# A change to a kernel

A Trainium2 kernel in Tile. Each change is traced through the code before it is run; then its result is given, and at the end why.

## The inputs

From the reference program:

~~~python
D_MODEL = 2048
BATCH = 1
SEQ = 256
DEPTH = 1
N_HEADS_A = 16
D_LAT = 256
D_HEAD_A = 128
D_ATTN = N_HEADS_A * D_HEAD_A
N_HEADS_IDX = 16
D_IDX = 64
TOPK_MAX = 256
Q_BLOCK = 128
D_RNN = 2048
N_BLK_RNN = 16
D_BLK_RNN = D_RNN // N_BLK_RNN
CONV_W = 4
LRU_C = 8.0
N_BUCKETS = 32
MAX_DIST = 128
ALPHA = (2 * DEPTH) ** 0.25
BETA = (8 * DEPTH) ** -0.25
LN_EPS = 1e-5
IN_SIZES = (N_HEADS_A * D_LAT, D_LAT, D_ATTN, N_HEADS_IDX * D_IDX, D_IDX, N_HEADS_IDX,
            D_RNN, D_RNN, D_MODEL, D_MODEL)
D_IN = sum(IN_SIZES)
SPLIT_POINTS = tuple(int(v) for v in np.cumsum(IN_SIZES)[:-1])
kernel_name = "hybrid_dsa_rglru_gated_deepnorm"
_drawn_inputs = setup_inputs
def setup_inputs(seed: int = 0) -> dict:
    key = jax.random.key(seed)
    ks = jax.random.split(key, 18)
    f32 = jnp.float32
    nrm = lambda k, shape, s: jax.random.normal(k, shape, f32) * s
    u = jax.random.uniform(ks[9], (DEPTH, D_RNN), f32, 0.9, 0.999)
    p = u ** (1.0 / LRU_C)
    lru_lambda = jnp.log(p) - jnp.log1p(-p)
    return {
        "x": jax.random.normal(ks[0], (BATCH, SEQ, D_MODEL), f32),
        "w_in": nrm(ks[1], (DEPTH, D_MODEL, D_IN), D_MODEL ** -0.5),
        "kv_norm_g": 1.0 + nrm(ks[2], (DEPTH, D_LAT), 0.02),
        "w_uv": nrm(ks[3], (DEPTH, N_HEADS_A, D_LAT, D_HEAD_A), D_LAT ** -0.5),
        "w_branch_a": nrm(ks[4], (DEPTH, D_ATTN, D_MODEL), BETA * D_ATTN ** -0.5),
        "conv_w": nrm(ks[5], (DEPTH, CONV_W, D_RNN), CONV_W ** -0.5),
        "conv_b": nrm(ks[6], (DEPTH, D_RNN), 0.02),
        "w_gate_a": nrm(ks[7], (DEPTH, N_BLK_RNN, D_BLK_RNN, D_BLK_RNN), D_BLK_RNN ** -0.5),
        "b_gate_a": nrm(ks[8], (DEPTH, D_RNN), 0.02),
        "w_gate_x": nrm(ks[10], (DEPTH, N_BLK_RNN, D_BLK_RNN, D_BLK_RNN), D_BLK_RNN ** -0.5),
        "b_gate_x": nrm(ks[11], (DEPTH, D_RNN), 0.02),
        "lru_lambda": lru_lambda,
        "w_branch_b": nrm(ks[12], (DEPTH, D_RNN, D_MODEL), BETA * D_RNN ** -0.5),
        "rel_bias": nrm(ks[13], (N_BUCKETS, N_HEADS_A), 0.5),
        "w_out": nrm(ks[14], (DEPTH, D_MODEL, D_MODEL), BETA * D_MODEL ** -0.5),
        "ln_g": 1.0 + nrm(ks[15], (DEPTH, D_MODEL), 0.02),
        "ln_b": nrm(ks[16], (DEPTH, D_MODEL), 0.02),
    }
def setup_inputs(seed=0):
    import zlib
    import numpy as np
    out = dict(_drawn_inputs(seed))
    spreads = {}
    factors = {'kv_norm_g': 8.0,
     'conv_b': 59.504,
     'w_gate_a': 32.112,
     'b_gate_a': 64.0,
     'b_gate_x': 64.0,
     'lru_lambda': 29.464,
     'rel_bias': 6.067,
     'ln_g': 7.535,
     'ln_b': 7.967,
     'w_gate_x': 8.0}
    for name, (base, spread) in spreads.items():
        noise = np.random.default_rng([zlib.crc32(name.encode()), seed]).standard_normal(out[name].shape)
        drawn = base * np.exp(spread * noise) if base else spread * noise
        out[name] = __import__('jax').numpy.asarray(drawn.astype(out[name].dtype))
    for name, factor in factors.items():
        out[name] = (out[name] * factor).astype(out[name].dtype)
    return out
~~~

## The kernel

This version passes the check below. Parts that the changes do not touch are left out, as marked.

~~~python
import math
from contextlib import ExitStack
import numpy as np
import concourse.bass as bass
import concourse.tile as tile
from concourse import mybir
from concourse._compat import with_exitstack
from concourse.masks import make_identity
F32 = mybir.dt.float32
F32R = mybir.dt.float32r
AF = mybir.ActivationFunctionType
OP = mybir.AluOpType
PSUM = bass.MemoryType.PSUM
DRAM = bass.MemoryType.DRAM
P = 128
T = 256
DM = 2048
KT = DM // P
# ... lines 19 to 27 left out
O_Q = 0
O_C = O_Q + NH * DL
O_AG = O_C + DL
O_QI = O_AG + DM
O_KI = O_QI + NI * DI
O_WI = O_KI + DI
O_XR = O_WI + NI
O_RG = O_XR + DM
O_GA = O_RG + DM
O_GB = O_GA + DM
A_K = DL + NI
A_Q = A_K + DI
NA = A_Q + 4 * P
VL = 512
HG = 4
SLAB = HG * VL
CHUNKS = ("ga", "ba", "gb", "bb")
def col_jobs():
# ... lines 46 to 60 stand in the diff
def layer(ctx, tc, ar, out):
    nc = tc.nc
    jobs = col_jobs()
    at, end = {}, 0
    for job in jobs:
        at[job] = end
        end += ticks(job)
    def pool(name, side=None, **kw):
        return tc.tile_pool(name=name, bufs=1, side=side, **kw)
    const = ctx.enter_context(pool("const"))
    wpool = ctx.enter_context(pool("wpool"))
    big = ctx.enter_context(pool("big"))
    ev = ctx.enter_context(pool("ev"))
    psum = ctx.enter_context(tc.tile_pool(name="psum", bufs=1, space=PSUM))
    dram = ctx.enter_context(tc.tile_pool(name="dram", bufs=1, space=DRAM))
    ctx.enter_context(tc.manual_schedule())
    def f(ap):
        return ap.bitcast(F32)
    def hi_of(hi, src):
# ... lines 80 to 95 stand in the diff
    def tick(t):
        for gen in agenda.pop(t, []):
            try:
                wait = next(gen)
            except StopIteration:
                continue
            spawn(t + (wait or 1), gen)
    zero = const.tile([P, P], mybir.dt.bfloat16, name="zero")
    nc.vector.memset(zero, 0.0)
    one = const.tile([P, 1], F32, name="one")
    nc.vector.memset(one, 1.0)
    nc.scalar.activation(one, one, AF.Copy)
    eps = const.tile([P, 1], F32, name="eps")
    nc.vector.memset(eps, EPS)
# ... lines 110 to 116 stand in the diff
    c8 = const.tile([P, 16], F32, name="c8")
    nc8 = const.tile([P, 16], F32, name="nc8")
    xs = big.tile([P, KT, 2 * T], F32R, name="xs")
    dv = dram.tile([NH, VL], F32, name="dv")
    dz = [dram.tile([P, HG, VL], F32, name=f"dz{g}") for g in range(NH // HG)]
    tiles = [job for job in jobs if job[0] not in CHUNKS]
    halves, where = [], {}
    for job in jobs:
        if job[0] == "q" and job[1] % 8 == 6:
            where["uv", job[1] // 8] = len(halves)
            halves.append(("wuv", job[1] // 8, 0))
        for pc in range(8 if job[0] in CHUNKS else 2):
            step = seven(job) and (seven(job)[0], seven(job)[1][pc])
            if step and step[1] is not None:
                where[step] = len(halves)
# ... lines 132 to 137 stand in the diff
    st = {"load": 0, "split": 0}
    def load_to(n):
        while st["load"] < min(n, len(halves)):
            i = st["load"]
            kind, a, s = halves[i]
            st["load"] += 1
            if kind in ("s1b", "s2b"):
                continue
# ... lines 146 to 169 stand in the diff
            if NO + 24 <= i < NO + 28:
# ... lines 171 to 177 stand in the diff
                    pieces.append((hi, lo))
                parts[i] = pieces
            else:
                if kind == "s1b":
# ... lines 182 to 187 stand in the diff
                    raw = raws[i] if kind == "s1a" else raws.pop(i)
                    src = [(slice(0, 1024), raw)]
                if kind == "s2a":
                    nc.vector.tensor_sub(form[k], form[k], raw[:, :512])
                hi = wpool.tile([P, 1024], F32R, name=f"hi{i}", tag="hi", bufs=5)
                lo = wpool.tile([P, 1024], F32R, name=f"lo{i}", tag="lo", bufs=5)
                for c, v in src:
                    hi_of(hi[:, c], v)
                for c, v in src:
                    lo_of(lo[:, c], v, hi[:, c])
                parts[i] = (hi, lo)
            st["split"] += 1
# ... lines 200 to 202 left out
    def mm6(o, pairs):
        n = len(pairs)
        for i, ((sh, sl), (mh, ml)) in enumerate(pairs):
            nc.tensor.matmul(o, sh, mh, start=i == 0, stop=False)
            nc.tensor.matmul(o, sh, ml, start=False, stop=False)
            nc.tensor.matmul(o, sl, mh, start=False, stop=i == n - 1)
# ... lines 209 to 215 left out
    with pool("pha", side="right") as pha:
# ... lines 217 to 228 left out
        def split_a(k):
# ... lines 230 to 233 left out
            lo = pha.tile([P, NA], F32R, name=f"alo{k}", tag="alo", bufs=3)
# ... lines 235 to 244 left out
        for k in range(KT):
# ... lines 246 to 253 left out
            hi, lo = sp.pop(k)
# ... lines 255 to 266 left out
            last = k == KT - 1
# ... lines 268 to 283 left out
        nc.scalar.activation(z, ssq, AF.Sqrt, scale=scale, bias=eps)
# ... lines 285 to 293 left out
    gt = ctx.enter_context(pool("gt"))
# ... lines 295 to 298 left out
    cT = {}
# ... lines 300 to 304 left out
    def post_a():
        kd = idx.tile([P, 2, 2, DI], F32, name="kd")
        pa = [idx.tile([P, A_Q], F32, name=f"pa{t}") for t in range(2)]
        ssq = idx.tile([P, 2], F32, name="ssq")
        tmp = idx.tile([P, 3, 2], F32, name="rt")
        nc.scalar.activation(pa[0], psc[0][:, :A_Q], AF.Copy)
        nc.vector.tensor_copy(pa[1], psc[1][:, :A_Q])
        yield
        for t in range(2):
            for e in range(2):
                nc.gpsimd.tensor_copy(kd[:, t, e, :], pa[t][:, A_K:A_Q])
            nc.scalar.activation(wi[:, t, :], pa[t][:, DL:A_K], AF.Copy, scale=DI ** -0.5 * NI ** -0.5)
# ... lines 317 to 321 left out
        ks[0] = slot("ks")
        hi_of(ks[0][:, :T], psk[:, :T])
        for t in range(2):
            junk = tmp_tile(f"junk{t}", "s")
            nc.scalar.activation(junk, pa[t][:, :DL], AF.Square, accum_out=ssq[:, t:t + 1])
        yield
        lo_of(ks[0][:, T:], psk[:, :T], ks[0][:, :T])
        yield 48
        rstd = yield from rsqrt(ssq, [tmp[:, i, :] for i in range(3)], 1.0 / DL)
        yield
        for t in range(2):
            nc.vector.scalar_tensor_tensor(cn[t], pa[t][:, :DL], rstd[:, t:t + 1], kvg, op0=OP.mult, op1=OP.mult)
        yield 9
        ps = aux_tile("pscT").rearrange("p (d s) -> p d s", d=2)
        for d in range(2):
            for t in range(2):
# ... lines 338 to 344 stand in the diff
            lo_of(cT[d][:, T:], ps[:, d, :], cT[d][:, :T])
    def post_qi(i, ps):
        s = yield from evac(ps, f"qi{i}")
        yield
        q = qis[i] = slot(f"qis{i}")
        heads = [(slice(0, DI), slice(DI, P), slice(0, T)), (slice(DI, P), slice(0, DI), slice(T, 2 * T))]
        for own, other, c in heads:
            hi_of(q[own, c], s[own, :])
        yield
        for own, other, c in heads:
            lo_of(q[other, c], s[own, :], q[own, c])
    def scores(i):
        q, k = qis[i], ks[0].rearrange("p (a s) -> p a s", a=2)
        pss = [aux_tile(f"pss{i}_{g}") for g in range(2)]
# ... lines 359 to 364 left out
        for g in range(2):
            rl.append(idx.tile([P, 2 * T], F32, name=f"rl{i}_{g}", tag="rl", bufs=4))
            nc.scalar.activation(rl[g][:, P:T], pss[g][:, P:T], AF.Copy)
# ... lines 368 to 372 left out
        for g in range(2):
            nc.gpsimd.tensor_scalar(rl[g][:, :P], rl[g][:, :P], 0.0, None, op0=OP.max)
# ... lines 375 to 421 left out
    bias = {}
    def load_bias(h):
        b = att.tile([P, 2, T], F32, name=f"bias{h}", tag="bias", bufs=2)
# ... lines 425 to 430 left out
        bias[h] = b
    vs = {}
    def values(g):
# ... lines 434 to 436 left out
        hi, lo = parts.pop(i)
# ... lines 438 to 443 left out
        def post():
            hi = att.tile([P, 2, 4 * P], F32R, name=f"vh{g}", tag="vh", bufs=2)
            lo = att.tile([P, 2, 4 * P], F32R, name=f"vl{g}", tag="vl", bufs=2)
# ... lines 447 to 453 left out
    qs = {}
    def post_q(i, ps):
# ... lines 456 to 458 left out
        if d == 0:
            qs[h] = att.tile([P, 2, 2 * T], F32R, name=f"qs{h}", tag="qs", bufs=2)
        hi_of(qs[h][:, d, :T], s)
        yield
        lo_of(qs[h][:, d, T:], s, qs[h][:, d, :T])
    us = {}
    def head(h):
        q = qs.pop(h)
        ps = aux_tile(f"psl{h}").rearrange("p (r s) -> p r s", r=2)
        mm6(ps[:, 0, :], [((q[:, d, P:T], q[:, d, T + P:]), (cT[d][:, :T], cT[d][:, T:])) for d in range(2)])
        for d in range(2):
            c = cT[d].rearrange("p (a s) -> p a s", a=2)[:, :, :P]
# ... lines 471 to 473 left out
        bm = bias.pop(h)
        lg = att.tile([P, T + P], F32, name=f"lg{h}", tag="lg", bufs=2)
        lr = (lg[:, :T], lg[:, T:])
        sm = att.tile([P, 8], F32, name=f"sm{h}", tag="sm", bufs=2)
        nc.scalar.activation(lr[1], ps[:, 1, P:], AF.Copy)
        yield
        nc.vector.tensor_add(bm[:, 1, :P], bm[:, 1, :P], lr[1])
        for r in range(2):
            nc.vector.tensor_tensor_reduce(out=lr[r], in0=ps[:, r, :W[r]], in1=bm[:, r, :W[r]], op0=OP.add,
                                           op1=OP.max, scale=1.0, scalar=TAKEN, accum_out=sm[:, r:r + 1])
        yield
        nc.vector.tensor_scalar(sm[:, 2:4], sm[:, 0:2], -DL ** -0.5, None, op0=OP.mult)
        yield
        for r in range(2):
            nc.scalar.activation(lr[r], lr[r], AF.Exp, scale=DL ** -0.5, bias=sm[:, 2 + r:3 + r],
                                 accum_out=sm[:, 4 + r:5 + r])
        yield
# ... lines 491 to 497 stand in the diff
        for s in range(2):
            nc.tensor.transpose(ps[:, (1 + s) * P:(2 + s) * P], lr[0][:, s * P:(s + 1) * P], ident)
        yield
        p0 = att.tile([P, 2 * T], F32R, name=f"pa{h}", tag="pa", bufs=2)
        p1 = att.tile([P, 2, P], F32R, name=f"pb{h}", tag="pb", bufs=2)
        hi_of(p0[:, :T], ps[:, :T])
        hi_of(p1[:, 0, :], ps[:, T:T + P])
        yield
        lo_of(p0[:, T:], ps[:, :T], p0[:, :T])
        lo_of(p1[:, 1, :], ps[:, T:T + P], p1[:, 0, :])
        yield 5
        g, e = divmod(h, 4)
        hi, lo = vs[g]
        c = slice(e * P, (e + 1) * P)
        ps = aux_tile(f"pspv{h}")
        late = ps.rearrange("p (a t) -> p a t", a=2)[:, :, P:]
        nc.tensor.matmul(ps, hi[:, 0, c], p0, start=True, stop=False)
        nc.tensor.matmul(late, hi[:, 1, c], p1, start=False, stop=False)
        nc.tensor.matmul(late, lo[:, 1, c], p1, start=False, stop=False)
        nc.tensor.matmul(ps[:, :T], lo[:, 0, c], p0[:, :T], start=False, stop=True)
        yield
        s = yield from evac(ps, f"pv{h}")
        yield
# ... lines 521 to 527 stand in the diff
    gates = {}
    def post_ag(i, ps):
        g = gate_tile(f"ag{i}") if i % 2 == 0 else gates["ag", i - 1]
        gates["ag", i] = g
        c = slice(i % 2 * T, (i % 2 + 1) * T)
        s = yield from evac(ps, f"ag{i}")
        yield
        nc.scalar.activation(g[:, c], s, AF.Sigmoid)
        yield
        nc.gpsimd.tensor_mul(g[:, c], g[:, c], s)
    def post_ga(i, pss):
        for t in range(2):
            g = gates["ga", i, t] = gate_tile(f"ga{i}_{t}")
            nc.scalar.activation(g, pss[t], AF.Sigmoid)
# ... lines 542 to 548 stand in the diff
        for t in range(2):
            g = gates["ga", i, t]
            nc.vector.tensor_mul(g, g, pss[t])
            yield
    def gate_bb(i):
        for t in range(2):
            g = gates["gb", i, t]
            nc.scalar.activation(g, g, AF.Sigmoid)
            yield 2
    def post_bb(i, pss):
        gs = [gates.pop(("gb", i, t)) for t in range(2)]
        for t in range(2):
            nc.vector.tensor_mul(gs[t], gs[t], pss[t])
            nc.vector.tensor_add(gs[t], gs[t], gates.pop(("ga", i, t)))
            yield
        yield 1 if i == 3 else 5
        for e in range(2):
            ps = aux_tile(f"psm{i}_{e}").rearrange("p (d s) -> p d s", d=2)
            for d in range(2):
                for t in range(2):
                    c = slice((2 * e + d) * P, (2 * e + d + 1) * P)
                    nc.tensor.transpose(ps[:, d, t * P:(t + 1) * P], gs[t][:, c], ident)
            yield
            d = slice(4 * i + 2 * e, 4 * i + 2 * e + 2)
            hi_of(xs[:, d, :T], ps)
            lo_of(xs[:, d, T:], ps, xs[:, d, :T])
    def lru_consts():
        lam = params[:, 7, :]
        t = const.tile([P, 4, 16], F32, name="lru")
        m, e, z, q = (t[:, i, :] for i in range(4))
        nc.vector.tensor_scalar(m, lam, -1.0, None, op0=OP.mult)
# ... lines 580 to 606 left out
    ri = {}
    def load_wg(q):
        raw = rp.tile([P, 4, 2 * P], F32, name=f"wgr{q}", tag="wgr", bufs=1)
        nc.sync.dma_start(raw, ar["wg"][q])
        yield 7 if q == 0 else 14
        hi = rp.tile([P, 4, 2 * P], F32R, name=f"wgh{q}", tag="wgh", bufs=2)
        lo = rp.tile([P, 4, 2 * P], F32R, name=f"wgl{q}", tag="wgl", bufs=2)
        hi_of(hi, raw)
        yield
        lo_of(lo, raw, hi)
        wgs[q] = (hi, lo)
    def post_xr(n, ps):
        xp = rp.tile([P, T + 3], F32, name=f"xp{n}", tag="xp", bufs=2)
# ... lines 620 to 622 left out
        xc = rp.tile([P, T], F32, name=f"xc{n}", tag="xc", bufs=4)
        nc.vector.tensor_scalar(xc, xp[:, 0:T], params[:, 0, n:n + 1], params[:, 4, n:n + 1],
                                op0=OP.mult, op1=OP.add)
        for k in range(1, 4):
            yield
            nc.vector.scalar_tensor_tensor(xc, xp[:, k:k + T], params[:, k, n:n + 1], xc,
                                           op0=OP.mult, op1=OP.add)
        yield
        xcs = rp.tile([P, 2 * T], F32R, name=f"xcs{n}", tag="xcs", bufs=3)
        hi_of(xcs[:, :T], xc)
        yield
        lo_of(xcs[:, T:], xc, xcs[:, :T])
        yield 3 if n == 15 else 5 if n % 2 else 6
        hi, lo = wgs[n // 4]
        ps = aux_tile(f"psg{n}")
        for g in range(2):
# ... lines 639 to 645 stand in the diff
        nc.vector.tensor_mul(t[:, T:], t[:, T:], xc)
    def decay(n):
        r, w = ri[n][:, :T], v[:, n, :]
        nc.scalar.activation(w, r, AF.Tanh, scale=c8[:, n:n + 1])
# ... lines 650 to 656 stand in the diff
        w = v[:, 4 * q:4 * q + 4, :]
        nc.scalar.activation(w, w, AF.Sqrt)
        yield
        nc.vector.memset(w[:, :, 0:1], 1.0)
        for n in range(4 * q, 4 * q + 4):
            yield
            nc.gpsimd.tensor_mul(v[:, n, :], v[:, n, :], ri[n][:, T:])
    def post_rg(n, ps):
        s = yield from evac(ps, f"rg{n}")
        yield
        g = tmp_tile(f"g{n}", "g", 2)
        nc.scalar.activation(g, s, AF.Sigmoid)
        h = ri[n][:, T:]
        nc.vector.tensor_tensor_scan(h, ri[n][:, :T], v[:, n, :], 0.0, op0=OP.mult, op1=OP.add)
        yield
        nc.vector.tensor_mul(g, g, s)
        yield
# ... lines 674 to 680 stand in the diff
    def load_fin():
        for e in range(2):
            nc.gpsimd.dma_start(y[e], ar["xres"][e * P:(e + 1) * P, :])
            yield 14
        for e, k in enumerate(("lng", "lnb")):
# ... lines 686 to 709 stand in the diff
            nc.vector.tensor_sub(v[1], v[0], a11)
            nc.vector.tensor_sub(v[3], a12, v[1])
            yield
            for i in range(4):
                hi_of(dst[i][:, :, 0, :], v[i])
            yield 2
            for i in range(4):
# ... lines 717 to 722 stand in the diff
        split_to(i + 5)
        load_to(i + 9)
        def a(row, t):
            return xs[:, row, t * P:(t + 1) * P], xs[:, row, T + t * P:T + (t + 1) * P]
        todo = {"s1": ((1, a(k, 0), i, 0), (5, S[1, k], i, 1), (6, S[2, k], i + 1, 0), (7, S[3, k], i + 1, 1)),
                "s2": ((2, a(8 + k, 0), i, 0), (3, S[4, k], i, 1), (4, a(8 + k, 1), i + 1, 0))}[phase]
        if k == 0:
            for p, *_ in todo:
                ps7[p] = aux_tile(f"ps7_{p}")
        for p, (mh, ml), n, e in todo:
            hi, lo = (v[:, e * 512:(e + 1) * 512] for v in parts[n])
            nc.tensor.matmul(ps7[p], mh, hi, start=k == 0, stop=False)
            nc.tensor.matmul(ps7[p], mh, lo, start=False, stop=False)
            nc.tensor.matmul(ps7[p], ml, hi, start=False, stop=k == 7)
            if e == 1:
                split_to(i + 6)
                load_to(i + 10)
        for n in (i, i + 1):
            parts.pop(n)
# ... lines 742 to 771 stand in the diff
    spawn(25, rel())
    spawn(D0 + 20, lru_consts())
    for i in range(8):
        spawn(12 + 8 * (i // 2) + 2 * (i % 2), scores(i))
    spawn(13 + 4 * 7 + 6, top_keys())
    for h in range(NH):
        spawn(D0 + 8 * h + 9, load_bias(h))
        spawn(D0 + 8 * h + 20, head(h))
# ... lines 780 to 788 stand in the diff
    def products(o, w, i, d, xd, t, first=True):
        hi, lo = w[i] if isinstance(w, list) else (p[:, i * 512:(i + 1) * 512] for p in w)
        mh = xd[:, t * P:(t + 1) * P]
        ml = xd[:, T + t * P:T + (t + 1) * P]
        nc.tensor.matmul(o, mh, hi, start=first and d == 0, stop=False)
        nc.tensor.matmul(o, mh, lo, start=False, stop=False)
        nc.tensor.matmul(o, ml, hi, start=False, stop=d == KT - 1)
    def seams(t):
        nonlocal att_stack, att, rnn_stack, rp, dec_stack, v, fin, y, gb
        if t == D0:
            idx_stack.close()
            att_stack = ExitStack()
            att = att_stack.enter_context(pool("att", side="right"))
# ... lines 802 to 805 left out
        if t == G0 + 14:
            rnn_stack.close()
            dec_stack = ExitStack()
            v = dec_stack.enter_context(pool("dec", side="right")).tile([P, 16, T], F32, name="decay")
        if t == FIN:
            dec_stack.close()
            fin = ctx.enter_context(pool("fin", side="right"))
            y = [fin.tile([P, DM], F32, name=f"y{e}") for e in range(2)]
            gb = [fin.tile([P, DM], F32, name=f"gb{e}") for e in range(2)]
            spawn(t, load_fin())
    att_stack = att = rnn_stack = rp = dec_stack = v = fin = y = gb = None
    def chunk(kind, i):
        rhs = us if kind in ("ba", "bb") else {k: xs[:, k, :] for k in range(KT)}
        pss = [acc_tile(f"ps_{kind}{i}_{t}") for t in range(2)]
        phase, steps = seven((kind, i)) or (None, (None,) * 8)
        for qt in range(16):
            t, n = at[kind, i] + qt, where[(kind, i), qt // 2]
            seams(t)
            if qt % 2 == 0 and steps[qt // 2] is not None:
                seven_step(phase, steps[qt // 2])
                if steps[qt // 2] == 7:
                    spawn(t, after_s1() if phase == "s1" else after_s2())
            for e in range(2):
                products(pss[e], parts[n], qt % 2, qt, rhs[qt], e)
            if qt % 2:
                parts.pop(n)
            tick(t)
            if qt % 2 == 0:
                split_to(n + 5)
                load_to(n + 9)
        spawn(t + 1, posts[kind](i, pss))
    def pair(kind, i):
        t0 = at[kind, i]
        if kind == "q" and i % 8 == 6:
            spawn(t0, values(i // 8))
        pss = [acc_tile(f"ps_{kind}{i + e}") for e in range(2)]
        for qt in range(8):
            t = t0 + qt
            seams(t)
            high, e, half = qt < 4, qt // 2 % 2, qt % 2
            n0 = where[(kind, i), 0]
            n = n0 + 2 * e + half
            w = parts[n][0 if high else 1]
            for kk in range(8):
                mm(pss[e], w[:, kk * P:(kk + 1) * P], xs[:, half * 8 + kk, :], high, high and half + kk == 0,
                   not high and half == 1 and kk == 7)
            if not high:
                parts.pop(n)
            tick(t)
            split_to(n + 5 if not high else n0 + 5)
# ... lines 856 to 861 stand in the diff
        elif i % 2 == 0:
            pair(kind, i)
    st6 = [fin.tile([P, 4, 6], F32, name=f"st{t}") for t in range(2)]
    mv = [fin.tile([P, 2], F32, name=f"mv{t}") for t in range(2)]
    tmp = [fin.tile([P, 4], F32, name=f"lt{t}") for t in range(2)]
    def residual(t, c, e, ps, done=False):
        to = ps if done else y[t][:, c]
        if not done:
            nc.vector.scalar_tensor_tensor(to, y[t][:, c], ALPHA, ps, op0=OP.mult, op1=OP.add)
        nc.vector.bn_stats(st6[t][:, e, :], to)
        rows.append((t, c, to))
    eye = const.tile([P, P], F32R, name="eye")
# ... lines 874 to 882 stand in the diff
        v = y[1][:, 3 * 512:]
        hi_of(eye, ident)
        nc.scalar.activation(ay[0], v, AF.Copy, scale=ALPHA)
        yield
        nc.vector.scalar_tensor_tensor(ay[1], v, ALPHA, f(ay[0]), op0=OP.mult, op1=OP.subtract)
        for ec in range(3):
            yield 2
            g = gb[0][:, ec * 512:(ec + 1) * 512]
            hi_of(ng[ec], g)
            yield
            q = slice(32, 64)
            lo_of(ng[ec][q], g[q], ng[ec][q])
    def out_post(ec, pss):
        c = slice(ec * 512, (ec + 1) * 512)
        for t in range(2):
            residual(t, c, ec, pss[t])
            yield
        v = y[1][:, c]
        nc.vector.tensor_mul(v, v, gb[0][:, c])
        yield
        hi_of(yg[ec][0], v)
        yield
        lo_of(yg[ec][1], v, yg[ec][0])
    rows = []
    def normalise(t):
# ... lines 908 to 910 left out
        for c, v in [(c, v) for u, c, v in rows if u == t]:
            if c.start == 512:
                theirs.append((slice(512, 768), v[:, :256]))
# ... lines 914 to 950 left out
        for ec in order:
# ... lines 952 to 963 left out
        for ec in order:
# ... lines 965 to 980 left out
    t0 = end
    spawn(t0 + 32, scaled_rows())
    for ec in range(3):
# ... lines 984 to 996 left out
    for t in range(2):
# ... lines 998 to 1001 left out
        for n in range(NO + 24, NO + 32):
# ... lines 1003 to 1006 left out
            t0 += 1
            split_to(len(halves))
        residual(t, slice(3 * 512, 4 * 512), 3, ps, done=t == 1)
# ... lines 1010 to 1014 left out
def t5_bucket(dist):
    n = np.maximum(dist, 0)
    nf = np.maximum(n, 1).astype(np.float32)
    large = 16 + (np.log(nf / np.float32(16)) / np.float32(math.log(8.0)) * np.float32(16)).astype(np.int32)
    return np.where(n < 16, n, np.minimum(large, 31))
def lay_out(x, w_in, kv_norm_g, w_uv, w_branch_a, conv_w, conv_b, w_gate_a, b_gate_a,
            w_gate_x, b_gate_x, lru_lambda, w_branch_b, rel_bias, w_out, ln_g, ln_b):
    w = w_in[0]
    ar = {}
    ar["xT"] = x[0].T.reshape(KT, P, T)
    ar["xres"] = x[0]
    ar["wA"] = np.concatenate([w[:, O_C:O_C + DL], w[:, O_WI:O_WI + NI], w[:, O_KI:O_KI + DI],
                               w[:, O_QI:O_QI + 4 * P]], axis=1).reshape(KT, P, NA)
    src = {"qi": O_QI, "ag": O_AG, "q": O_Q, "xr": O_XR, "rg": O_RG}
    tiles = [job for job in col_jobs() if job[0] not in CHUNKS]
    wt = np.empty((len(tiles), P, KT, P), np.float32)
    for j, (kind, i) in enumerate(tiles):
        o = src[kind] + i * P
        wt[j] = w[:, o:o + P].reshape(KT, P, P).transpose(1, 0, 2)
    ar["wt"] = wt
    for kind, m in (("ga", w[:, O_GA:O_GA + DM]), ("gb", w[:, O_GB:O_GB + DM]),
                    ("ba", w_branch_a[0]), ("bb", w_branch_b[0]), ("o", w_out[0])):
# ... lines 1037 to 1042 stand in the diff
    ar["params"] = np.stack([c.reshape(16, P).T for c in cols], axis=1)
    ar["kvg"], ar["lng"], ar["lnb"] = kv_norm_g[:1], ln_g[:1], ln_b[:1]
    ar["relb"] = np.pad(rel_bias, ((0, P - 32), (0, P - NH)))
    t = np.arange(T)
    ar["causal"] = np.where(t[None, :] <= t[:, None], np.float32(0), np.float32(NEG)).reshape(2, P, T).transpose(1, 0, 2)
    ar["onehot"] = (np.arange(P)[:, None] == t5_bucket(T - 1 - np.arange(VL))[None, :]).astype(np.float32)
    return {k: np.ascontiguousarray(v) for k, v in ar.items()}
def kernel(**inputs):
    import concourse.bacc as _bacc
    from concourse.bass_utils import run_bass_kernel_spmd as _run
    arrays = lay_out(**{k: np.asarray(v) for k, v in inputs.items()})
    nc = _bacc.Bacc("TRN2", target_bir_lowering=False, num_devices=1)
    aps = {k: nc.dram_tensor(f"in_{k}", a.shape, mybir.dt.from_np(a.dtype), kind="ExternalInput").ap()
           for k, a in arrays.items()}
    out = nc.dram_tensor("out_0", (T, DM), F32, kind="ExternalOutput").ap()
# ... lines 1058 to 1060 left out
    return r.results[0]["out_0"].reshape(1, T, DM)
~~~

## The check

Each version is built for the chip and then run in the instruction-level simulator with its race detector on. The run must end, and the outputs must be finite and agree with the reference within bounds. A version can fail by a data race, a semaphore race, a deadlock, NaN or inf, wrong values, a read of memory that it has not written, or a refusal by the build. The simulator fills memory that was never written with NaN and refuses most reads of bytes that still belong to an earlier tile. Tile gives a tile its slot at its first write; tiles of one tag take their slots in the order in which the code first writes them, while other ready work may be reordered; a deadlock over slots is found when the kernel is built.

## Change 1, to the kernel above

~~~diff
--- before.py
+++ after.py
@@ -46,15 +46,20 @@
     jobs = [("qi", i) for i in range(4, 8)]
     jobs += [("ag", i) for i in range(16)]
     jobs += [("q", i) for i in range(2 * NH)]
-    jobs += [("ga", i) for i in range(3)] + [("ba", i) for i in range(4)]
+    jobs += [("ga", i) for i in range(2)] + [("ba", i) for i in range(4)]
     jobs += [("xr", i) for i in range(16)]
-    jobs += [("gb", i) for i in range(1, 4)] + [("rg", i) for i in range(16)]
+    jobs += [("gb", i) for i in range(1, 3)] + [("rg", i) for i in range(16)]
     jobs += [("bb", i) for i in range(4)]
     return jobs
 def seven(job):
     return {("ba", 1): ("s1", (0, None, 1, None, 2, None, 3, None)),
             ("ba", 2): ("s1", (4, None, 5, None, 6, None, 7, None)),
             ("ba", 3): ("s2", tuple(range(8)))}.get(job)
+def quarters(pair):
+    steps = [("j1", k) for k in range(8)] + [("j2", k) for k in range(8)]
+    steps += [("j3", k) for k in range(4)] + [("j4", k) for k in range(8)]
+    n = (0, 0, 0, 2, 2, 2, 2, 0, 3, 3, 2, 2, 2, 3, 2, 3)
+    return steps[sum(n[:pair]):sum(n[:pair + 1])]
 def ticks(job):
     return 16 if job[0] in CHUNKS else 4
 @with_exitstack
@@ -80,16 +85,22 @@
         nc.scalar.activation(hi, src, AF.Copy)
     def lo_of(lo, src, hi):
         nc.vector.tensor_sub(lo, src, f(hi))
+    accs, auxs = [0, 1, 2, 3], [4, 5, 6, 7]
+    def bank(n, name):
+        return psum.tile([P, 512], F32, name=name, tag=f"bank{n}", bufs=1)
     def acc_tile(name):
-        return psum.tile([P, 512], F32, name=name, tag="acc", bufs=4)
+        accs.append(accs.pop(0))
+        return bank(accs[-1], name)
     def aux_tile(name):
-        return psum.tile([P, 512], F32, name=name, tag="aux", bufs=4)
-    def slot(name, dt=F32R):
-        return big.tile([P, 2 * T], dt, name=name, tag="slot", bufs=16)
+        auxs.append(auxs.pop(0))
+        return bank(auxs[-1], name)
+    def slot(name, dt=F32R, late=False):
+        tag, bufs = ("late", 2) if late else ("slot", 14)
+        return big.tile([P, 2 * T], dt, name=name, tag=tag, bufs=bufs)
     def tmp_tile(name, tag, bufs=3):
         return ev.tile([P, T], F32, name=name, tag=tag, bufs=bufs)
-    def gate_tile(name):
-        return gt.tile([P, 2 * T], F32, name=name, tag="gate", bufs=16)
+    def gate_tile(name, tag="gate"):
+        return gt.tile([P, 2 * T], F32, name=name, tag=tag, bufs=8)
     agenda = {}
     def spawn(t, gen):
         agenda.setdefault(t, []).append(gen)
@@ -110,7 +121,7 @@
     ident = const.tile([P, P], F32, name="ident")
     make_identity(nc, ident)
     params = const.tile([P, 8, 16], F32, name="params")
-    causal = const.tile([P, 2, T], F32, name="causal")
+    causal = const.tile([P, 2, T], F32, name="causal", tag="causal", bufs=1)
     mask = const.tile([P, 2, T], F32, name="mask")
     kvg = const.tile([P, DL], F32, name="kvg")
     relb = const.tile([P, P], F32, name="relb")
@@ -132,6 +143,10 @@
                 halves += [(step[0] + e, step[1], 0) for e in "ab"]
             where[job, pc] = len(halves)
             halves.append(("w" + job[0], job[1], pc) if job[0] in CHUNKS else ("wt", tiles.index(job), pc))
+        if job[0] == "q" and job[1] % 2:
+            for step in quarters(job[1] // 2):
+                where[step] = len(halves)
+                halves.append((*step, 0))
     NO = len(halves)
     halves += [("wo", ec, pc) for ec in range(4) for pc in range(8)]
     raws, parts = {}, {}
@@ -146,24 +161,44 @@
             if kind == "s1a":
                 nc.sync.dma_start(form[a], ar["wgb"][0, 4 + a // 2, :, a % 2, :])
             raw = wpool.tile([P, 1024], F32, name=f"raw{i}", tag="raw", bufs=4)
+            raws[i] = raw
+            if kind in ("j2", "j4"):
+                src = ar["wgb"][3] if kind == "j2" else ar["wga"][2]
+                nc.sync.dma_start(raw[:, :512], src[4 + a // 2, :, a % 2, :])
+                continue
             if kind == "wt":
                 src = ar["wt"][a, :, s * 8:(s + 1) * 8, :].rearrange("p k c -> p (k c)")
+            elif kind == "j1":
+                src = ar["wj"][a].rearrange("p k c -> p (k c)")
+            elif kind == "j3":
+                src = ar["wga"][2, a].rearrange("p k c -> p (k c)")
             elif kind in ("s1a", "s2a"):
                 src = ar["ws"][a + (8 if kind == "s2a" else 0)].rearrange("p k c -> p (k c)")
             else:
                 src = ar[kind][a, s].rearrange("p k c -> p (k c)")
             nc.sync.dma_start(raw, src)
-            raws[i] = raw
     form = {}
     def sums(i):
-        k, raw = halves[i][1], raws[i]
+        kind, k, _ = halves[i]
+        raw = raws[i]
+        if kind == "j1":
+            return nc.vector.tensor_sub(form[k], raw[:, 512:], raw[:, :512])
+        if kind == "j2":
+            return nc.vector.tensor_sub(form[k], raw[:, :512], form[k])
+        if kind == "j3":
+            for e in range(2):
+                c = slice(e * 512, (e + 1) * 512)
+                nc.vector.tensor_sub(raw[:, c], form[2 * k + e], raw[:, c])
+            return
+        if kind == "j4":
+            return nc.vector.tensor_sub(raw[:, 512:], form[k], raw[:, :512])
         nc.vector.tensor_sub(raw[:, 512:], raw[:, 512:], raw[:, :512])
         nc.vector.tensor_sub(form[k], form[k], raw[:, 512:])
     def split_to(n):
         while st["split"] < min(n, len(halves)):
             i = st["split"]
             kind, k, _ = halves[i]
-            if i + 1 < len(halves) and halves[i + 1][0] == "s1a":
+            if i + 1 < len(halves) and halves[i + 1][0] in ("s1a", "j1", "j2", "j3", "j4"):
                 load_to(i + 2)
                 sums(i + 1)
             load_to(i + 1)
@@ -171,7 +206,8 @@
                 raw = raws.pop(i)
                 pieces = []
                 for e in range(2):
-                    hi, lo = slot(f"wh{i}_{e}"), slot(f"wl{i}_{e}")
+                    late = i == NO + 27 and e == 1
+                    hi, lo = slot(f"wh{i}_{e}", late=late), slot(f"wl{i}_{e}", late=late)
                     c = raw[:, e * 512:(e + 1) * 512]
                     hi_of(hi, c)
                     lo_of(lo, c, hi)
@@ -182,6 +218,8 @@
                     raw = raws.pop(i - 1)
                     nc.vector.tensor_sub(raw[:, 512:], form[k], raw[:, :512])
                     src = [(slice(0, 512), form[k]), (slice(512, 1024), raw[:, 512:])]
+                elif kind in ("j1", "j2"):
+                    src = [(slice(0, 512), raws.pop(i)[:, :512]), (slice(512, 1024), form[k])]
                 elif kind == "s2b":
                     src = [(slice(0, 512), form[k])]
                 else:
@@ -338,7 +376,7 @@
                 nc.tensor.transpose(ps[:, d, t * P:(t + 1) * P], cn[t][:, d * P:(d + 1) * P], ident)
         yield
         for d in range(2):
-            cT[d] = slot(f"cT{d}")
+            cT[d] = slot(f"cT{d}", late=True)
             hi_of(cT[d][:, :T], ps[:, d, :])
         yield
         for d in range(2):
@@ -491,7 +529,7 @@
         nc.vector.reciprocal(sm[:, 6:8], sm[:, 4:6])
         yield
         for r in range(2):
-            nc.vector.tensor_scalar(lr[r], lr[r], sm[:, 6 + r:7 + r], None, op0=OP.mult)
+            nc.scalar.activation(lr[r], lr[r], AF.Copy, scale=sm[:, 6 + r:7 + r])
         yield 3
         ps = aux_tile(f"pspT{h}")
         nc.tensor.transpose(ps[:, :P], lr[1], ident)
@@ -521,7 +559,7 @@
         u = tmp_tile(f"ua{h}", "u", 2)
         nc.vector.tensor_mul(u, s, gates.pop(("ag", h))[:, h % 2 * T:(h % 2 + 1) * T])
         yield
-        us[h] = slot(f"ua{h}")
+        us[h] = slot(f"ua{h}", late=h > 13)
         hi_of(us[h][:, :T], u)
         yield
         lo_of(us[h][:, T:], u, us[h][:, :T])
@@ -542,7 +580,7 @@
             yield
     def post_gb(i, pss):
         for t in range(2):
-            g = gates["gb", i, t] = gate_tile(f"gb{i}_{t}")
+            g = gates["gb", i, t] = gate_tile(f"gb{i}_{t}", "form")
             nc.scalar.activation(g, pss[t], AF.Copy)
             yield
     def post_ba(i, pss):
@@ -639,7 +677,7 @@
             c = slice(g * P, (g + 1) * P)
             mm6(ps[:, g * T:(g + 1) * T], [((hi[:, n % 4, c], lo[:, n % 4, c]), (xcs[:, :T], xcs[:, T:]))])
         yield
-        t = ri[n] = slot(f"ri{n}", F32)
+        t = ri[n] = slot(f"ri{n}", F32, late=n > 13)
         nc.scalar.activation(t[:, :T], ps[:, :T], AF.Sigmoid, bias=params[:, 5, n:n + 1])
         nc.scalar.activation(t[:, T:], ps[:, T:], AF.Sigmoid, bias=params[:, 6, n:n + 1])
         yield
@@ -650,7 +688,7 @@
         nc.scalar.activation(r, r, AF.Exp, scale=nc8[:, n:n + 1])
         yield
         a2 = tmp_tile(f"a2{n}", "u", 2)
-        nc.scalar.activation(a2, r, AF.Square)
+        nc.gpsimd.tensor_mul(a2, r, r)
         yield
         nc.vector.scalar_tensor_tensor(w, a2, 1.0, w, op0=OP.add, op1=OP.mult)
     def roots(q):
@@ -674,7 +712,7 @@
         u = tmp_tile(f"ub{n}", "u", 2)
         nc.vector.tensor_mul(u, h, g)
         yield
-        us[n] = slot(f"ub{n}")
+        us[n] = slot(f"ub{n}", late=n > 13)
         hi_of(us[n][:, :T], u)
         yield
         lo_of(us[n][:, T:], u, us[n][:, :T])
@@ -686,24 +724,31 @@
             nc.gpsimd.dma_start(gb[e], ar[k].to_broadcast([P, DM]))
             yield 14
     S = {}
-    def quarter_sums():
+    def load_quarters(n):
         x = []
         for j in range(8):
-            x.append(gate_tile(f"form{j}"))
+            x.append(gate_tile(f"form{n}_{j}", "form"))
             form[j] = x[j]
             nc.gpsimd.dma_start(x[j].rearrange("p (k t) -> p k t", k=2),
                                 ar["xT"][2 * j:2 * j + 2].rearrange("k p t -> p k t"))
-        yield 24
+        return x
+    def four(x, j):
+        first, second = (x[e].rearrange("p (k t) -> p k t", k=2) for e in (j, j + 4))
+        return [v[:, :, c] for v in (first, second) for c in (slice(0, P), slice(P, T))]
+    def rows2(t):
+        return t.rearrange("p (k t) -> p k t", k=2)
+    def quarter_sums():
+        x = load_quarters(1)
+        yield 12
         def piece(tag, bufs, n=1):
             t = att.tile([P, n, 2, 2, P], F32R, name=f"s_{tag}{len(S)}", tag=tag, bufs=bufs)
             return [t[:, i] for i in range(n)]
-        homes = [("qs", "vh"), ("qs", "vl"), ("vh", "vl"), ("bias", "bias", "pa", "pa")]
+        homes = [("vh", "vl"), ("qs", "bias", "bias"), ("qs", "pa", "pa"), ("vh", "vl")]
         for j in range(4):
-            yield 4 if j == 0 else 2
+            yield (1, 3, 4, 2)[j]
             dst = [p for tag in homes[j] for p in piece(tag, 2, 1 if tag in ("bias", "pa") else 2)]
-            first, second = (x[e].rearrange("p (k t) -> p k t", k=2) for e in (j, j + 4))
-            a11, a21, a12, a22 = (v[:, :, c] for v in (first, second) for c in (slice(0, P), slice(P, T)))
-            v = [tmp_tile(f"sum{j}_{i}", tag, bufs).rearrange("p (k t) -> p k t", k=2)
+            a11, a21, a12, a22 = four(x, j)
+            v = [rows2(tmp_tile(f"sum{j}_{i}", tag, bufs))
                  for i, (tag, bufs) in enumerate((("g", 2), ("g", 2), ("u", 2), ("r", 3)))]
             nc.vector.tensor_add(v[0], a21, a22)
             nc.vector.tensor_sub(v[2], a11, a21)
@@ -717,6 +762,99 @@
                 lo_of(dst[i][:, :, 1, :], v[i], dst[i][:, :, 0, :])
                 for e in range(2):
                     S[i + 1, 2 * j + e] = (dst[i][:, e, 0, :], dst[i][:, e, 1, :])
+    SJ = {}
+    def early_sums():
+        x = load_quarters(0)
+        yield 16
+        homes = {(s, j): slot(f"sj{s}_{j}").rearrange("p (k e t) -> p k e t", k=2, e=2)
+                 for s, j in [(1, j) for j in range(4)] + [(s, j) for j in range(4) for s in (2, 4)]}
+        for j in range(4):
+            yield 3
+            a11, a21, a12, a22 = four(x, j)
+            v = {s: rows2(tmp_tile(f"sumj{j}_{s}", tag, 2)) for s, tag in ((1, "g"), (2, "g"), (4, "u"))}
+            nc.vector.tensor_add(v[1], a21, a22)
+            nc.vector.tensor_sub(v[2], v[1], a11)
+            nc.vector.tensor_sub(v[4], a12, v[2])
+            yield
+            for s in v:
+                hi_of(homes[s, j][:, :, 0, :], v[s])
+            yield 2
+            for s in v:
+                lo_of(homes[s, j][:, :, 1, :], v[s], homes[s, j][:, :, 0, :])
+                for e in range(2):
+                    SJ[s, 2 * j + e] = (homes[s, j][:, e, 0, :], homes[s, j][:, e, 1, :])
+    def late_sum(j):
+        d, e = (rows2(tmp_tile(f"s3{i}_{j}", "s")) for i in "de")
+        x = [f(xs[:, 2 * j:2 * j + 2, c:c + P]) for c in (0, P, T, T + P)]
+        nc.gpsimd.tensor_sub(d, x[0], x[1])
+        nc.gpsimd.tensor_sub(e, x[2], x[3])
+        nc.gpsimd.tensor_add(d, d, e)
+        yield 2
+        if j % 2:
+            spare = const.tile([P, 2, T], F32R, name=f"spare{j}", tag="causal", bufs=1)
+            hi, lo = (spare[:, i, :] for i in range(2))
+        else:
+            hi, lo = (ev.tile([P, T], F32R, name=f"s3{i}_{j}", tag="g", bufs=2) for i in "hl")
+        hi, lo = rows2(hi), rows2(lo)
+        hi_of(hi, d)
+        yield
+        lo_of(lo, d, hi)
+        for i in range(2):
+            SJ[3, 2 * j + i] = (hi[:, i, :], lo[:, i, :])
+    psj = {}
+    cq = {}
+    def quarter_step(job, k):
+        i = where[job, k]
+        split_to(i + 5)
+        load_to(i + 9)
+        def a(row, t):
+            return xs[:, row, t * P:(t + 1) * P], xs[:, row, T + t * P:T + (t + 1) * P]
+        todo = {"j1": lambda: ((1, a(k, 0)), (5, SJ[1, k])),
+                "j2": lambda: ((3, SJ[4, k]), (6, SJ[2, k])),
+                "j3": lambda: ((7, SJ[3, 2 * k]), (7, SJ[3, 2 * k + 1])),
+                "j4": lambda: ((2, a(8 + k, 0)), (4, a(8 + k, 1)))}[job]()
+        if k == 0:
+            for p in sorted({p for p, _ in todo}):
+                psj[p] = bank(3 if p in (1, 2, 3) else 7, f"psj_{p}")
+        for e, (p, (mh, ml)) in enumerate(todo):
+            hi, lo = (v[:, e * 512:(e + 1) * 512] for v in parts[i])
+            last = k == (3 if job == "j3" else 7) and (p != 7 or e == 1)
+            nc.tensor.matmul(psj[p], mh, hi, start=k == 0 and (p != 7 or e == 0), stop=False)
+            nc.tensor.matmul(psj[p], mh, lo, start=False, stop=False)
+            nc.tensor.matmul(psj[p], ml, hi, start=False, stop=last)
+        parts.pop(i)
+        split_to(i + 6)
+        load_to(i + 10)
+    def after_j1():
+        for n, p in (("a", 1), ("c", 5)):
+            cq[n] = gate_tile(f"cq_{n}")
+            nc.scalar.activation(cq[n], psj[p], AF.Copy)
+            yield 9
+    def after_j2():
+        cq["b"] = gate_tile("cq_b")
+        nc.vector.tensor_add(cq["b"], psj[6], cq["a"])
+        yield
+        nc.gpsimd.tensor_add(cq["c"], cq["c"], cq["b"])
+        yield 8
+        cq["d"] = gate_tile("cq_d")
+        nc.vector.tensor_add(cq["d"], psj[3], cq["c"])
+    def after_j3():
+        nc.vector.tensor_add(cq["b"], psj[7], cq["b"])
+        yield
+        nc.vector.tensor_add(cq["c"], psj[7], cq["c"])
+    def after_j4():
+        nc.vector.tensor_add(cq["a"], psj[2], cq["a"])
+        yield
+        nc.vector.tensor_sub(cq["b"], cq["b"], psj[4])
+        accs.insert(0, 3)
+        auxs.insert(0, 7)
+        gates["gb", 3, 0], gates["gb", 3, 1] = cq["d"], cq["c"]
+        yield 20
+        for t, n in enumerate("ab"):
+            gates["ga", 2, t] = cq[n]
+            nc.scalar.activation(cq[n], cq[n], AF.Sigmoid)
+            yield
+    after = {"j1": after_j1, "j2": after_j2, "j3": after_j3, "j4": after_j4}
     ps7 = {}
     def seven_step(phase, k):
         i = where[phase, k]
@@ -742,30 +880,34 @@
         split_to(i + 7)
         load_to(i + 11)
     def after_s1():
-        u = {p: att.tile([P, 512], F32, name=f"u{p}", tag="bias", bufs=2) for p in (1, 3)}
+        u = [att.tile([P, 2, 512], F32, name=f"u{i}", tag="qs", bufs=2) for i in range(2)]
+        u1, u3, u4, c22 = u[0][:, 0, :], u[0][:, 1, :], u[1][:, 0, :], u[1][:, 1, :]
+        nc.scalar.activation(u1, ps7[1], AF.Copy)
+        nc.vector.tensor_add(u4, ps7[6], u1)
+        nc.vector.tensor_add(u3, ps7[7], u4)
+        yield
+        nc.vector.tensor_add(c22, ps7[5], u3)
+        nc.vector.tensor_add(u4, ps7[5], u4)
+        ps7["u"] = u1, u3, u4, c22
+    def after_s2():
+        u1, u3, u4, c22 = ps7["u"]
+        nc.vector.tensor_add(u1, ps7[2], u1)
+        nc.vector.tensor_sub(u3, u3, ps7[4])
         for t in range(2):
-            gates["gb", 0, t] = gate_tile(f"gb0_{t}")
-        u4, c22 = gates["gb", 0, 0], gates["gb", 0, 1]
-        nc.scalar.activation(u[1], ps7[1], AF.Copy)
-        nc.vector.tensor_add(u4, ps7[6], u[1])
-        nc.vector.tensor_add(u[3], ps7[7], u4)
-        yield
-        nc.vector.tensor_add(c22, ps7[5], u[3])
-        nc.vector.tensor_add(u4, ps7[5], u4)
-        ps7["u"] = u
-    def after_s2():
-        u, c12 = ps7["u"], gates["gb", 0, 0]
-        nc.vector.tensor_add(u[1], ps7[2], u[1])
-        nc.vector.tensor_sub(u[3], u[3], ps7[4])
-        yield
-        nc.vector.tensor_add(c12, ps7[3], c12)
-        for t in range(2):
-            g = gates["ga", 3, t] = gate_tile(f"ga3_{t}")
-            nc.scalar.activation(g, u[1 + 2 * t], AF.Sigmoid)
+            gates["gb", 0, t] = gate_tile(f"gb0_{t}", "form")
+        yield
+        nc.vector.tensor_add(gates["gb", 0, 0], ps7[3], u4)
+        nc.scalar.activation(gates["gb", 0, 1], c22, AF.Copy)
+        for t, v in enumerate((u1, u3)):
+            g = gates["ga", 3, t] = gate_tile(f"ga3_{t}", "form")
+            nc.scalar.activation(g, v, AF.Sigmoid)
     posts = {"qi": post_qi, "ag": post_ag, "q": post_q, "ga": post_ga, "ba": post_ba, "xr": post_xr,
              "rg": post_rg, "gb": post_gb, "bb": post_bb}
     D0, C0, G0 = at["q", 0], at["xr", 0], at["gb", 1]
-    spawn(at["ga", 0] + 4, quarter_sums())
+    spawn(D0 - 16, early_sums())
+    for j, pair in enumerate((11, 11, 12, 12)):
+        spawn(D0 + 8 * pair - (4 if j < 2 else -1) + j % 2, late_sum(j))
+    spawn(at["ga", 0] + 3, quarter_sums())
     spawn(0, post_a())
     for i in range(4):
         spawn(1 + i, post_qi(i, psq[i]))
@@ -780,9 +922,9 @@
     for q in range(4):
         spawn(C0 + 4 if q == 0 else C0 + 16 * q - 3, load_wg(q))
     for n in range(16):
-        spawn(G0 + 14 + 2 * n, decay(n))
+        spawn(G0 + 14 + 4 * n // 3, decay(n))
     for q in range(4):
-        spawn(G0 + 50 + q, roots(q))
+        spawn(G0 + 37 + q // 2, roots(q))
     for i in range(4):
         spawn(at["bb", i] + 4, gate_bb(i))
     FIN = at["bb", 1]
@@ -856,6 +998,14 @@
             load_to(n + 9 if not high else n0 + 9)
             if not high and half:
                 spawn(t + 1, posts[kind](i + e, pss[e]))
+        if kind == "q":
+            for job, k in quarters(i // 2):
+                if (job, k) == ("j1", 0):
+                    accs.remove(3)
+                    auxs.remove(7)
+                quarter_step(job, k)
+                if k == (3 if job == "j3" else 7):
+                    spawn(t0 + 8, after[job]())
     for kind, i in jobs:
         if kind in CHUNKS:
             chunk(kind, i)
@@ -874,9 +1024,9 @@
     mcol = const.tile([P, P], F32R, name="mcol")
     mrow = const.tile([P, P], F32R, name="mrow")
     minus = const.tile([P, 2], F32, name="minus")
-    ay = [gt.tile([P, 512], F32R, name=f"ay{e}", tag="gate", bufs=16) for e in range(2)]
-    yg = [[gt.tile([P, 512], F32R, name=f"yg{ec}_{e}", tag="gate", bufs=16) for e in range(2)] for ec in range(3)]
-    ng = [gt.tile([P, 512], F32R, name=f"ng{ec}", tag="gate", bufs=16) for ec in range(3)]
+    ay = [gt.tile([P, 512], F32R, name=f"ay{e}", tag="gate", bufs=8) for e in range(2)]
+    yg = [[gt.tile([P, 512], F32R, name=f"yg{ec}_{e}", tag="gate", bufs=8) for e in range(2)] for ec in range(3)]
+    ng = [gt.tile([P, 512], F32R, name=f"ng{ec}", tag="form", bufs=8) for ec in range(3)]
     def scaled_rows():
         nc.vector.memset(f(mcol), 0.0)
         nc.vector.memset(minus, -1.0)
@@ -1037,6 +1187,8 @@
         ar["w" + kind] = m.reshape(8, 2, P, 4, 512).transpose(3, 0, 2, 1, 4)
     ar["ws"] = np.stack([w[:, O_GA + 3 * 512:O_GA + 4 * 512].reshape(KT, P, 512),
                          w[:, O_GB:O_GB + 512].reshape(KT, P, 512)], axis=2)
+    ar["wj"] = np.stack([w[:DM // 2, O_GA + 2 * 512:O_GA + 3 * 512].reshape(KT // 2, P, 512),
+                         w[:DM // 2, O_GB + 3 * 512:O_GB + 4 * 512].reshape(KT // 2, P, 512)], axis=2)
     ar["wuv"] = w_uv[0].reshape(4, 4, 2, P, P).transpose(0, 3, 2, 1, 4).reshape(4, 1, P, 2, 4 * P)
     ar["wg"] = np.stack([w_gate_a[0], w_gate_x[0]], axis=2).reshape(4, 4, P, 2 * P).transpose(0, 2, 1, 3)
     cols = [*conv_w[0], conv_b[0], b_gate_a[0], b_gate_x[0], lru_lambda[0]]
~~~

### Trace

1. Hunks in order.
- `col_jobs` drops `ga2` and `gb3`; `quarters` spreads 28 steps (j1 8, j2 8, j3 4, j4 8) over q pairs.
- PSUM becomes tags `bank0`..`bank7`, rotated through `accs` and `auxs`; `slot` 16 becomes 14 plus `late` 2; `gate` 16 becomes 8 plus `form` 8.
- `causal` gets a tag.
- `halves`, `load_to`, `sums`, `split_to` learn j1..j4 (`raw`, `form`, `hi`, `lo`).
- The last `wh`/`wl` pair, `cT`, and `us`/`ri` above 13 go to `late`.
- Softmax scaling moves to ScalarE, `a2` to GpSimd, `gb` gates to `form`.
- `quarter_sums` is retimed with new homes.
- New `early_sums`, `late_sum`, `quarter_step`, `after_j1..4`.
- `after_s1/s2` use tag `qs`.
- `decay`, `roots` retimed; `pair` borrows banks 3 and 7; `ng` to `form`; new input `wj`.

2. Clock. D0 = 16+64 = 80. Relative to D0: pair p at 8p, ga0 128, ga1 144, ba0 160, ba1 176, ba3 208. The counts n sum to 28: j1 after pairs 3-6, j2 after 8-10, j3 after 11-12, j4 after 13-15. Each job's last step spawns its `after`, at 56, 88, 104, 128.

3. Algebra. B11, B21 are the k-halves of ga2; B12, B22 those of gb3. j1: `form = raw[512:] - raw[:512]` = T1; products P1 = a11·B11, P5 = S1·T1. j2: `form` = B22−T1 = T2; P3 = S4·B22, P6 = S2·T2. j3: `wga[2, a]` holds B11 rows 2a, 2a+1, and T2−B11 = B22−B12, against S3. j4: T4 = T2−B21; P2 = a12·B21, P4 = a22·T4. Then b = P1+P6, c = P5+b, d = P3+c = C12, b += P7, c += P7 = C22, a += P2 = C11, b −= P4 = C21. So gb3 = (d, c) and ga2 = sigmoid(a, b), the right blocks. `late_sum` forms hi(a11)−hi(a21) plus lo(a11)−lo(a21), which is S3.

4. Unwritten bytes? j2 loads `raw[:, :512]` and both its sum and its `src` read only that half. j4 loads the same half; `sums` writes `raw[:, 512:]` one split earlier. `SJ[1,0..1]` is set at tick 6, the last j at 24; first uses are after ticks 31 and 71. `SJ[3,0..3]` is set at 87, 88 and used after 95; `SJ[3,4..7]` at 100, 101, used after 103. Every name has its writer first.

5. Is `form` overwritten before its x content is read? `early_sums` reads at 3, 9, 15, 21. Pair 2's last `split_to` stops inside pair 3's own halves, so `sums(j1,0)` comes at tick 24. The second load at 131 follows all j4 sums, so the eight `form` slots have no reader left. `quarter_sums` reads at 144, 150, 157, 162; the s1a DMA into `form[0]` is issued at 160, `form[1]` at 168, the rest later. Each overwrite follows its read.

6. Tag `slot`. Twelve homes leave two slots. `ua{h}` is written near 8h+40 (`evac` is left out, so within a tick or two): ua0, ua1 take the two. ua2 near 56 follows j1's last matmuls, after tick 55, which free four homes for ua2..5; ua6 near 88 follows j2's end after 87, which frees eight. ua14 near 152 needs a `late` slot; `head(15)` reads `cT` at 140. `ub{n}` is written after the last read of `ri[n]`, in the same tag. No shortage arises.

7. Tag `gate`. Eight `ag` tiles fill it and are freed near 47, 63, 79, 95, 111, 127, 143, 159. Requests: cq_a 56, cq_c 65, cq_b 88, cq_d 97, ga0 144/145, ga1 160/161. Each follows a release. `form` later holds gb0, ga3, gb1, gb2: eight. The tail takes 2+6 `gate` and 3 `form` tiles after `post_bb(3)`.

8. Homes in `att`. j0 at 145 takes the `vh`/`vl` slots of group 2, last read at 124. j1 takes `qs` and both `bias`, last read 140 and 142. j2 at 158 takes `pa` after head 15's matmuls near 155; j3 at 163 takes group 3's `vh`/`vl`. Sizes are 1024 and 512 floats, equal to the tags. The `qs` homes hold only S1, S2, read in s1, so `u` finds them free after step 7.

9. `g`, `s`, `causal`. `s3h_0/s3l_0` hold both `g` slots from 86 until after 95; the next pair is written at 99. spare1 is read after 95, spare3 written at 100. With three `s` slots GpSimd may stall at 85, but the VectorE reads that free a slot depend only on earlier GpSimd work. The readers of `causal` are left out; the printed `head` lines do not read it.

10. Banks 3 and 7. psj1, psj5 are read at 56, 65; j2 writes after 71. psj6 is read at 88, j3 writes bank 7 after 95. psj3 at 97 and psj7 at 104/105 precede j4 after 111. Both return at 129, after their reads. With three accumulators, a pair's `pss[1]` reuses the bank evacuated at the previous qt 6. `start` is set once per bank, for p = 7 only at k = 0, e = 0; this is what the Trainium skill, "PSUM — Partial Sum Buffer", asks of groups in a bank. Could pair 3's `pss[1]` sit in bank 3, evacuated at tick 32, after psj1's first write? Then `split_to(i + 6)` could block the evacuating engine. That depends on the count of earlier `acc_tile` calls, and bank 7 on `values`; those lines are left out.

11. `hi`/`lo`/`raw`. `quarter_step` splits i..i+4 (five slots), pops i, then splits i+5; loads stay four ahead. Before pairs 7, 11, 15 the five are `uv` plus four `wt`, which fits.

12. Recurrence. `decay(15)` runs at G0+34, 35, before `roots` at G0+37, 38. `roots(0)` multiplies n = 0 at G0+39. `post_rg(0)` starts at G0+38 and scans at G0+39 or later; it is queued behind `roots(0)`, respawned during tick G0+37. n = 1: multiply at 40, scan at 41 or later.

13. Operands. The GpSimd instructions touch `xs`, `d`, `e`, `cq`, `ri`, `a2`, all SBUF. Each VectorE add has at most one PSUM input. The Trainium skill, "ScalarE: Activation LUTs", lists a per-partition pointer as a form of scale; it does not spell out what Copy's own operand handling allows. SBUF totals are unchanged: 14+2, 8+8, and the spares share `causal`.

14. Weighing. No printed line gives a certain fault. Possible ones, by rank: a slot deadlock on a borrowed bank (step 10), a late reader of `causal`, a refusal of the pointer scale. The riskiest new access is the overwrite of `form[0]` by the s1a DMA at 160, closed by `yield 12` and the first wait of `(1, 3, 4, 2)`, which put its read at 144. The version is expected to pass.

Verdict before the run: it passes the check (chance of passing: 68 in 100).

### Result

The version passed the check. It also gave the right result on a Trainium2 chip.

## Why change 1 passed

A near version deadlocked:

~~~text
DeadlockException: Deadlock detected!
Tile cq_c_3164 (needed by I-3165, InstActivation from kernel.py::830) is waiting for a slot of tag 'gate' of pool 'gt' (bufs=8); all of that tag's slots are held by ag10_1645, ag12_1786, ag14_1893, ag2_1129, ag4_1283, ag6_1407, ag8_1525, cq_a_3143.
Tile raw87_3238 (needed by I-3239, InstDMACopy from kernel.py::179) is waiting for a slot of tag 'raw' of pool 'wpool' (bufs=4); all of that tag's slots are held by raw83_3075, raw84_3087, raw85_3100, raw86_3123.
If the tiles on a line above must be live at the same time, raise bufs= for their tag or give some of them another tag.
  line 1209, in kernel: with tile.TileContext(nc) as tc:
~~~

From that version to this one:

~~~diff
--- before.py
+++ after.py
@@ -59,5 +59,5 @@
     steps = [("j1", k) for k in range(8)] + [("j2", k) for k in range(8)]
     steps += [("j3", k) for k in range(4)] + [("j4", k) for k in range(8)]
-    n = (0, 0, 0, 2, 2, 2, 2, 3, 2, 2, 1, 2, 2, 3, 2, 3)
+    n = (0, 0, 0, 2, 2, 2, 2, 0, 3, 3, 2, 2, 2, 3, 2, 3)
     return steps[sum(n[:pair]):sum(n[:pair + 1])]
 def ticks(job):
@@ -122,5 +122,5 @@
     make_identity(nc, ident)
     params = const.tile([P, 8, 16], F32, name="params")
-    causal = const.tile([P, 2, T], F32, name="causal")
+    causal = const.tile([P, 2, T], F32, name="causal", tag="causal", bufs=1)
     mask = const.tile([P, 2, T], F32, name="mask")
     kvg = const.tile([P, DL], F32, name="kvg")
@@ -792,5 +792,6 @@
         yield 2
         if j % 2:
-            hi, lo = (causal[:, i, :].bitcast(F32R) for i in range(2))
+            spare = const.tile([P, 2, T], F32R, name=f"spare{j}", tag="causal", bufs=1)
+            hi, lo = (spare[:, i, :] for i in range(2))
         else:
             hi, lo = (ev.tile([P, T], F32R, name=f"s3{i}_{j}", tag="g", bufs=2) for i in "hl")
@@ -814,6 +815,6 @@
                 "j4": lambda: ((2, a(8 + k, 0)), (4, a(8 + k, 1)))}[job]()
         if k == 0:
-            for n, p in zip((3, 7), sorted({p for p, _ in todo})):
-                psj[p] = bank(n, f"psj_{p}")
+            for p in sorted({p for p, _ in todo}):
+                psj[p] = bank(3 if p in (1, 2, 3) else 7, f"psj_{p}")
         for e, (p, (mh, ml)) in enumerate(todo):
             hi, lo = (v[:, e * 512:(e + 1) * 512] for v in parts[i])
@@ -829,12 +830,12 @@
             cq[n] = gate_tile(f"cq_{n}")
             nc.scalar.activation(cq[n], psj[p], AF.Copy)
-            yield
+            yield 9
     def after_j2():
-        for n in "bd":
-            cq[n] = gate_tile(f"cq_{n}")
+        cq["b"] = gate_tile("cq_b")
         nc.vector.tensor_add(cq["b"], psj[6], cq["a"])
         yield
         nc.gpsimd.tensor_add(cq["c"], cq["c"], cq["b"])
-        yield 2
+        yield 8
+        cq["d"] = gate_tile("cq_d")
         nc.vector.tensor_add(cq["d"], psj[3], cq["c"])
     def after_j3():
~~~

The tightest place is tag `gate`, cut to `bufs=8` while eight `ag` tiles fill it. Each holds two heads and is last read by `nc.vector.tensor_mul(u, s, gates.pop(("ag", h))...)`, at 8h+37 after D0 plus any yields in the unprinted `evac` and lines 471 to 473. `ag0` frees at 45 or later, `ag2` at 61, `ag6` at 93.

`after_j1` starts at 56, and `cq_a` takes the slot of `ag0`. `yield 9` puts the first write of `cq_c` at 65, behind head 3's multiply. The near version had a bare `yield`, so 57. Its message shows `cq_c_3164` waiting on seven `ag` tiles and `cq_a_3143`.

The rule comes from the message: a tile's first write needs a free slot of its tag. The kernel runs under `tc.manual_schedule()`, so each engine keeps its instructions in the order written. Likely the waiting Copy held back ScalarE work that head 3 needs, and the `hi_of` calls that, with their `lo_of`, must run before `raw83`..`raw86` are freed, hence the wait of `raw87_3238`. The message does not name the cycle. That build gave no program.

`yield 8` moves `cq_d` from 91 to 97, behind `ag6`; a deadlock at 91 is not run. The 0 in `n` for pair 7 starts j2 after tick 71, behind the read of `psj[5]` at 65; the other order is not run.

The trace in hindsight. The forecast was right. Step 7 decided it: `cq_c` at 65 and `cq_d` at 97 follow releases. Step 14 ranked a deadlock on a borrowed bank first and called the `form[0]` overwrite the riskiest access; it did not list `gate`.

Step 6 is false in "after tick 55, which free four homes": each j1 pair ends the reads of one home, after 31, 39, 47 and 55. Likewise "after 87, which frees eight": two end after 71, four after 79, two after 87. The margin is wider than stated. Step 12 is false in "`decay(15)` runs at G0+34, 35": `decay` has two yields, so its last instruction comes at G0+36, still before `roots(3)` at G0+38.

The write ticks of step 6 and the release ticks of step 7 guessed the yields of `evac`. Steps 9 and 10 rested on left-out lines, step 13 on an open page. The build, the check and the chip run settle the bank, `causal` and pointer-scale doubts.

To carry over. When a change cuts `bufs` of a tag and adds tiles to it in a manually scheduled kernel, list the tick of each new tile's first write against the tick of the last read that frees a slot, and find the `yield` that puts the write later.
